# A change to a kernel

A Trainium2 kernel in Tile. Each change is traced through the code before it is run; then its result is given, and at the end why.

## The inputs

From the reference program:

~~~python
D_MODEL = 2048
BATCH = 1
SEQ = 256
DEPTH = 1
MEM_LEN = 256
CONV_WIDTH = 1024
CONV_K = 31
SSM_WIDTH = 1024
SSM_GROUP = 16
SSM_GROUPS = SSM_WIDTH // SSM_GROUP
SSM_STATE = 64
XA_HEADS = 4
XA_HEAD_DIM = D_MODEL // XA_HEADS
D_FF = 5632
FFN_K = 3
EPS = 1e-6
DT_MIN = 1e-3
DT_MAX = 1e-1
IN_COLS = 2 * CONV_WIDTH + SSM_WIDTH + 2 * D_MODEL
kernel_name = "griffin_gated_conformer_s5_hybrid"
_drawn_inputs = setup_inputs
def setup_inputs(seed: int = 0) -> dict:
    key = jax.random.key(seed)
    ks = iter(jax.random.split(key, 40))
    def nrm(shape, scale):
        return jax.random.normal(next(ks), shape, jnp.float32) * scale
    def gain(shape):
        return 1.0 + nrm(shape, 0.02)
    L = DEPTH
    n = jnp.arange(SSM_STATE, dtype=jnp.float32)
    a_re = -0.5 + nrm((L, SSM_GROUPS, SSM_STATE), 0.01)
    a_im = math.pi * n[None, None, :] + nrm((L, SSM_GROUPS, SSM_STATE), 0.01)
    log_dt = jax.random.uniform(next(ks), (L, SSM_GROUPS), jnp.float32,
                                math.log(DT_MIN), math.log(DT_MAX))
    return {
        "x": nrm((BATCH, SEQ, D_MODEL), 1.0),
        "mem": nrm((BATCH, MEM_LEN, D_MODEL), 1.0),
        "mix_norm_g": gain((L, D_MODEL)),
        "w_in": nrm((L, D_MODEL, IN_COLS), D_MODEL ** -0.5),
        "conv_dw_w": nrm((L, CONV_K, CONV_WIDTH), CONV_K ** -0.5),
        "conv_dw_b": nrm((L, CONV_WIDTH), 0.02),
        "conv_ln_g": gain((L, CONV_WIDTH)),
        "conv_ln_b": nrm((L, CONV_WIDTH), 0.02),
        "conv_w_pw": nrm((L, CONV_WIDTH, D_MODEL), CONV_WIDTH ** -0.5),
        "ssm_a_re": a_re,
        "ssm_a_im": a_im,
        "ssm_log_dt": log_dt,
        "ssm_b_re": nrm((L, SSM_GROUPS, SSM_STATE, SSM_GROUP), (2 * SSM_GROUP) ** -0.5),
        "ssm_b_im": nrm((L, SSM_GROUPS, SSM_STATE, SSM_GROUP), (2 * SSM_GROUP) ** -0.5),
        "ssm_c_re": nrm((L, SSM_GROUPS, SSM_GROUP, SSM_STATE), SSM_STATE ** -0.5),
        "ssm_c_im": nrm((L, SSM_GROUPS, SSM_GROUP, SSM_STATE), SSM_STATE ** -0.5),
        "ssm_d": nrm((L, SSM_WIDTH), 1.0),
        "ssm_w_glu": nrm((L, SSM_WIDTH, 2 * D_MODEL), SSM_WIDTH ** -0.5),
        "w_out": nrm((L, D_MODEL, D_MODEL), D_MODEL ** -0.5),
        "xa_norm_g": gain((L, D_MODEL)),
        "mem_norm_g": gain((L, D_MODEL)),
        "xa_w_q": nrm((L, D_MODEL, D_MODEL), D_MODEL ** -0.5),
        "xa_w_kv": nrm((L, D_MODEL, 2 * D_MODEL), D_MODEL ** -0.5),
        "xa_w_o": nrm((L, D_MODEL, D_MODEL), D_MODEL ** -0.5),
        "ffn_norm_g": gain((L, D_MODEL)),
        "ffn_w_up": nrm((L, D_MODEL, 2 * D_FF), D_MODEL ** -0.5),
        "ffn_dw_w": nrm((L, FFN_K, 2 * D_FF), FFN_K ** -0.5),
        "ffn_w_down": nrm((L, D_FF, D_MODEL), D_FF ** -0.5),
        "final_norm_g": gain((D_MODEL,)),
    }
def setup_inputs(seed=0):
    import zlib
    import numpy as np
    out = dict(_drawn_inputs(seed))
    spreads = {}
    factors = {'mix_norm_g': 5.92,
     'conv_dw_b': 4.057,
     'conv_ln_g': 6.924,
     'conv_ln_b': 8.0,
     'ssm_a_re': 8.0,
     'ssm_a_im': 3.495,
     'ssm_log_dt': 3.572,
     'ssm_b_re': 4.967,
     'ssm_b_im': 4.943,
     'ssm_c_re': 4.972,
     'ssm_c_im': 4.917,
     'xa_norm_g': 8.0,
     'mem_norm_g': 8.0,
     'ffn_norm_g': 3.976,
     'final_norm_g': 2.733}
    for name, (base, spread) in spreads.items():
        noise = np.random.default_rng([zlib.crc32(name.encode()), seed]).standard_normal(out[name].shape)
        drawn = base * np.exp(spread * noise) if base else spread * noise
        out[name] = __import__('jax').numpy.asarray(drawn.astype(out[name].dtype))
    for name, factor in factors.items():
        out[name] = (out[name] * factor).astype(out[name].dtype)
    return out
~~~

## The kernel

This version passes the check below.

~~~python
import math
from contextlib import ExitStack
import concourse.bass as bass
import concourse.tile as tile
from concourse import mybir
from concourse._compat import with_exitstack
F32 = mybir.dt.float32
F32R = mybir.dt.float32r
AF = mybir.ActivationFunctionType
ALU = mybir.AluOpType
AX = mybir.AxisListType
PSUM = bass.MemoryType.PSUM
DRAM = bass.MemoryType.DRAM
D = 2048
T = 256
EPS = 1e-6
MAGIC = 12582912.0
TWO_PI = 6.2831850
C1 = 6.28125
C2 = 0.0019353071795864769
PAIRS = (range(0, 6), range(6, 11))
XSCALE = 1.0 / math.sqrt(512.0)
PC = {}
_o = 0
for _n, _w in (("mix_g", 16), ("xa_g", 16), ("mem_g", 16), ("ffn_g", 16), ("fin_g", 16),
               ("cdw", 248), ("cdb", 8), ("lng", 8), ("lnb", 8), ("sd", 8),
               ("a_re", 32), ("a_im", 32), ("ldt", 32), ("fdw", 264)):
    PC[_n] = (_o, _o + _w)
    _o += _w
PCOLS = _o
CCOLS = 128 + 128 + 64
class Body:
    AHEAD = 2
    RAW = 3
    ROOM = 1.5
    def __init__(self, ctx, tc, i, out):
        self.ctx, self.tc, self.i, self.out = ctx, tc, i, out
        nc = self.nc = tc.nc
        self.const = ctx.enter_context(tc.tile_pool(name="const", bufs=1))
        self.wp = ctx.enter_context(tc.tile_pool(name="wp", bufs=1))
        self.xa = ctx.enter_context(tc.tile_pool(name="xa", bufs=1))
        self.sp = ctx.enter_context(tc.tile_pool(name="sp", bufs=1))
        self.mmp = ctx.enter_context(tc.tile_pool(name="mmp", bufs=2, space=PSUM))
        self.axp = ctx.enter_context(tc.tile_pool(name="axp", bufs=4, space=PSUM))
        self.dp = ctx.enter_context(tc.tile_pool(name="dp", bufs=1, space=DRAM))
        self.bg, self.later = [], []
        self.slot = self.loaded = self.prepped = 0
        self.raws, self.split = {}, {}
        self.spare = 0.0
        self.n = 0
        self.plan = self.order()
    def order(self):
        o = []
        def g(w, blocks, kqs):
            o.extend((w, nb, kq) for nb in blocks for kq in kqs)
        k4, k2 = range(4), range(2)
        g("w_in", (4, 5, 2, 0, 3, 1, *range(6, 14)), k4)
        g("xa_w_kv", range(8), k4)
        g("conv_w_pw", range(4), k2)
        for b in range(4):
            g("ssm_w_glu", (4 + b, b), k2)
        g("w_out", range(4), k4)
        g("xa_w_q", range(4), k4)
        g("xa_w_o", (0, 1), range(3))
        g("xa_w_o", (0, 1), (3,))
        g("xa_w_o", (2, 3), k4)
        for pairs in PAIRS:
            for q in pairs:
                g("ffn_w_up", (q, 11 + q), k4)
            g("ffn_w_down", range(4), pairs)
        return o
    def nm(self, s):
        self.n += 1
        return f"{s}_{self.n}"
    def st(self, shape=(128, 4, 256), dt=F32, tag="st", bufs=3):
        return self.sp.tile(list(shape), dt, tag=tag, name=self.nm(tag), bufs=bufs)
    def xc(self):
        return self.st(tag="xc", bufs=2)
    def aux(self):
        return self.axp.tile([128, 512], F32, tag="aux", name=self.nm("aux"))
    def par(self, name, j=0, n=1):
        a = PC[name][0] + j
        return self.prm[:, a:a + n]
    def setup(self):
        nc = self.nc
        self.cst = self.const.tile([128, CCOLS], F32, name="cst")
        self.prm = self.const.tile([128, PCOLS], F32, name="prm")
        self.col = self.const.tile([128, 4], F32, name="col")
        self.ident = self.cst[:, 0:128]
        self.ones = self.cst[:, 128:256]
        self.tv = self.cst[:, 256:320]
        nc.vector.memset(self.col[:, 0:1], EPS)
        nc.vector.memset(self.col[:, 1:2], math.pi / 2)
        self.epsc = self.col[:, 0:1]
        self.hpic = self.col[:, 1:2]
        nc.scalar.activation(self.col[:, 2:3], self.col[:, 0:1], AF.Tanh)
    def defer(self, k, fn, us=0.0):
        self.later.append((self.slot + k, us, fn))
    def spread(self, gen, cost, until):
        self.bg.append([gen, cost, until, 0.0, 0])
        return gen
    def step(self, b):
        try:
            c = next(b[0])
            if c < 0:
                b[4] = self.slot - c
                return 0.0
            b[1] -= c
            b[3] -= c
            return c
        except StopIteration:
            self.bg.remove(b)
            return 0.0
    def pump(self):
        self.spare = min(self.spare, 0.0) + self.ROOM
        for x in [x for x in self.later if x[0] <= self.slot]:
            self.later.remove(x)
            self.spare -= x[1]
            x[2]()
        for b in list(self.bg):
            b[3] += max(b[1], 0.5) / max(1, b[2] - self.slot)
        for b in list(self.bg):
            while b in self.bg and b[3] > 0 and b[4] <= self.slot and self.spare > 0:
                self.spare -= self.step(b)
        self.slot += 1
    def drain(self, g):
        for b in list(self.bg):
            if b[0] is g:
                while b in self.bg:
                    self.step(b)
    def load(self, n):
        while self.loaded < min(n, len(self.plan)):
            w, nb, kq = self.plan[self.loaded]
            raw = self.wp.tile([128, 4, 512], F32, tag="raw", name=self.nm("raw"), bufs=self.RAW)
            if self.loaded == 0:
                for h in range(2):
                    self.nc.sync.dma_start(out=raw[:, 2 * h:2 * h + 2, :], in_=self.i[w][nb, kq][:, 2 * h:2 * h + 2, :])
            else:
                self.nc.sync.dma_start(out=raw, in_=self.i[w][nb, kq])
            self.raws[self.loaded] = raw
            self.loaded += 1
    def prep(self, upto):
        nc = self.nc
        while self.prepped <= upto and self.prepped < 2 * len(self.plan):
            s = self.prepped
            i, h = divmod(s, 2)
            if h == 0:
                self.load(i + self.RAW)
            hi, lo = (self.wp.tile([128, 2, 512], F32R, tag=t, name=self.nm(t), bufs=self.AHEAD + 1) for t in ("hi", "lo"))
            src = self.raws[i][:, 2 * h:2 * h + 2, :]
            nc.scalar.copy(hi, src)
            nc.vector.tensor_sub(lo, src, hi.bitcast(F32))
            self.split[s] = hi, lo
            if h == 1:
                del self.raws[i]
            self.prepped += 1
    def piece(self, w, nb, kq):
        for h in range(2):
            assert self.plan[self.slot // 2] == (w, nb, kq) and self.slot % 2 == h
            self.prep(self.slot + self.AHEAD)
            hi, lo = self.split.pop(self.slot)
            for k in range(2):
                yield 2 * h + k, hi[:, k, :], lo[:, k, :]
            self.pump()
    def mm_piece(self, ps, w, nb, kq, xh, xl, first, last):
        nc = self.nc
        for kt, wh, wl in self.piece(w, nb, kq):
            for ct in range(4):
                o = ps[:, ct // 2, (ct % 2) * 256:(ct % 2) * 256 + 256]
                c = slice(ct * 128, ct * 128 + 128)
                st = first and kt == 0 and ct % 2 == 0
                nc.tensor.matmul(o, wh[:, c], xh[:, kt, :], start=st, stop=False, skip_group_check=True)
                nc.tensor.matmul(o, wh[:, c], xl[:, kt, :], start=False, stop=False, skip_group_check=True)
            for ct in range(4):
                o = ps[:, ct // 2, (ct % 2) * 256:(ct % 2) * 256 + 256]
                c = slice(ct * 128, ct * 128 + 128)
                nc.tensor.matmul(o, wl[:, c], xh[:, kt, :], start=False, stop=last and kt == 3, skip_group_check=True)
    def mm_tile(self):
        return self.mmp.tile([128, 2, 512], F32, tag="mm", name=self.nm("mm"))
    def gemm(self, w, nb, xs, kqs=None, after=None):
        ps = self.mm_tile()
        kqs = list(range(len(xs))) if kqs is None else kqs
        for n, kq in enumerate(kqs):
            self.mm_piece(ps, w, nb, kq, xs[n][0], xs[n][1], n == 0, n == len(kqs) - 1)
            if after is not None:
                after(n)
        return ps.rearrange("p a (b t) -> p (a b) t", b=2)
    def gemm_tok(self, w, nb, xs):
        nc = self.nc
        ps = self.mm_tile()
        for n, (xh, xl) in enumerate(xs):
            for kt, wh, wl in self.piece(w, nb, n):
                for mt in range(2):
                    m = slice(mt * 128, mt * 128 + 128)
                    st = n == 0 and kt == 0
                    nc.tensor.matmul(ps[:, mt, :], xh[:, kt, m], wh, start=st, stop=False)
                    nc.tensor.matmul(ps[:, mt, :], xl[:, kt, m], wh, start=False, stop=False)
                for mt in range(2):
                    m = slice(mt * 128, mt * 128 + 128)
                    nc.tensor.matmul(ps[:, mt, :], xh[:, kt, m], wl, start=False, stop=n == len(xs) - 1 and kt == 3)
        return ps
    def split_tiles(self, pool, tag, c, bufs=1):
        return tuple(pool.tile([128, 4, 256], F32R, tag=f"{tag}{x}{c}", name=self.nm(tag + x), bufs=bufs)
                     for x in "hl")
    def norm_split(self, src, gname, c, hi, lo):
        nc = self.nc
        for j in range(4):
            nc.scalar.activation(hi[:, j, :], src[:, j, :], AF.Copy, scale=self.par(gname, 4 * c + j))
        for j in range(4):
            nc.vector.scalar_tensor_tensor(out=lo[:, j, :], in0=src[:, j, :], scalar=self.par(gname, 4 * c + j),
                                           in1=hi[:, j, :].bitcast(F32), op0=ALU.mult, op1=ALU.subtract)
        self.spare -= 1.6
    def plain_split(self, src, hi, lo):
        self.nc.scalar.copy(hi, src)
        self.nc.vector.tensor_sub(lo, src, hi.bitcast(F32))
        self.spare -= 1.1
    def sq_acc(self, src, acc, first):
        nc = self.nc
        if first:
            nc.scalar.activation(acc, src, AF.Square)
        else:
            sq = self.st()
            nc.scalar.activation(sq, src, AF.Square)
            self.defer(1, lambda: nc.vector.tensor_add(acc, acc, sq), 1.1)
    def acc_tile(self):
        return self.sp.tile([128, 4, 256], F32, tag="acc", name=self.nm("acc"), bufs=1)
    def rs_tile(self):
        return self.sp.tile([128, 256], F32, tag="rs", name=self.nm("rs"), bufs=3)
    def fold(self, acc):
        nc = self.nc
        nc.vector.tensor_add(acc[:, 0:2, :], acc[:, 0:2, :], acc[:, 2:4, :])
        nc.vector.tensor_add(acc[:, 0, :], acc[:, 0, :], acc[:, 1, :])
        return acc[:, 0, :]
    def colsum(self, s):
        ps = self.aux()
        self.nc.tensor.matmul(ps[:, 0:256], self.ones, s, start=True, stop=True)
        return ps[:, 0:256]
    def root(self, ps, n, rs):
        nc = self.nc
        sd = self.rs_tile()
        nc.scalar.activation(sd, ps, AF.Sqrt, scale=1.0 / n, bias=self.epsc)
        nc.vector.reciprocal(rs, sd)
    def rs_later(self, acc, n, at):
        rs = self.rs_tile()
        box = []
        self.defer(at[0], lambda: self.fold(acc), 1.0)
        self.defer(at[1], lambda: box.append(self.colsum(acc[:, 0, :])))
        self.defer(at[2], lambda: self.root(box[0], n, rs), 1.7)
        return rs
    def bc4(self, rs):
        return rs.unsqueeze(1).to_broadcast([128, 4, 256])
    def scaled(self, out, ps, rs):
        self.nc.vector.tensor_tensor(out=out, in0=ps, in1=self.bc4(rs), op=ALU.mult)
        self.spare -= 1.2
    def store(self, dst, src, k=1):
        self.defer(k, lambda: self.nc.sync.dma_start(out=dst, in_=src))
    def ssm_prep(self, P):
        nc, par = self.nc, self.par
        v = nc.vector
        W = P.tile([128, 32, 32], F32, tag="co", name="ssw", bufs=1)
        k = [0]
        def new():
            k[0] += 1
            return W[:, k[0] - 1, :]
        def new4():
            k[0] += 4
            return W[:, k[0] - 4:k[0], :]
        ar, dt, va, th, f, t0, t1 = (new() for _ in range(7))
        ai = par("a_im", 0, 32)
        nc.scalar.activation(dt, par("ldt", 0, 32), AF.Exp)
        v.tensor_scalar(ar, par("a_re", 0, 32), -1e-4, None, ALU.min)
        yield -1
        v.tensor_mul(va, dt, ar)
        v.tensor_mul(th, dt, ai)
        v.tensor_scalar(t0, th, 1.0 / (2 * math.pi), MAGIC, ALU.mult, ALU.add)
        v.tensor_scalar(t0, t0, MAGIC, None, ALU.subtract)
        v.scalar_tensor_tensor(out=t1, in0=t0, scalar=-C1, in1=th, op0=ALU.mult, op1=ALU.add)
        v.scalar_tensor_tensor(out=t1, in0=t0, scalar=-C2, in1=t1, op0=ALU.mult, op1=ALU.add)
        v.tensor_scalar(f, t1, 1.0 / (2 * math.pi), None, ALU.mult)
        yield 0.8
        fk = P.tile([128, 4, 32], F32, name="fk")
        mg = P.tile([128, 4, 32], F32, name="mg")
        vk, rk = new4(), new4()
        for q in range(4):
            v.tensor_scalar(fk[:, q, :], f, float(q + 1), None, ALU.mult)
            v.tensor_scalar(vk[:, q, :], va, float(q + 1), None, ALU.mult)
        v.tensor_scalar(rk, fk, MAGIC, MAGIC, ALU.add, ALU.subtract)
        v.tensor_sub(fk, fk, rk)
        yield 1.0
        yield -1
        th2, sh = new(), new()
        sn, cs = new4(), new4()
        nc.scalar.activation(mg, vk, AF.Exp)
        nc.scalar.activation(th2, va, AF.Tanh, scale=0.5)
        nc.scalar.activation(sh, fk[:, 0, :], AF.Sin, scale=TWO_PI / 2)
        nc.scalar.activation(sn, fk, AF.Sin, scale=TWO_PI)
        nc.scalar.activation(cs, fk, AF.Abs)
        nc.scalar.activation(cs, cs, AF.Sin, scale=-TWO_PI, bias=self.hpic)
        yield -2
        v.tensor_mul(sn, sn, mg)
        v.tensor_mul(cs, cs, mg)
        self.r4, self.f4 = mg[:, 3, :], fk[:, 3, :]
        nr, den, zr, zi = (new() for _ in range(4))
        v.tensor_scalar(t0, th2, -1.0, 1.0, ALU.mult, ALU.add)
        v.reciprocal(t0, t0)
        v.tensor_mul(t0, t0, th2)
        v.tensor_mul(t1, sh, sh)
        v.tensor_mul(t1, t1, mg[:, 0, :])
        v.tensor_sub(nr, t0, t1)
        v.tensor_scalar(nr, nr, 2.0, None, ALU.mult)
        yield 1.3
        ni = sn[:, 0, :]
        v.tensor_mul(den, ar, ar)
        v.tensor_mul(t0, ai, ai)
        v.tensor_add(den, den, t0)
        v.reciprocal(den, den)
        v.tensor_mul(t0, nr, ar)
        v.tensor_mul(t1, ni, ai)
        v.tensor_add(t0, t0, t1)
        v.tensor_mul(zr, t0, den)
        v.tensor_mul(t0, ni, ar)
        v.tensor_mul(t1, nr, ai)
        v.tensor_sub(t0, t0, t1)
        v.tensor_mul(zi, t0, den)
        yield 1.5
        self.apr, self.api, self.apn = (P.tile([128, 32, 3], F32, name=x) for x in ("apr", "api", "apn"))
        self.zpr, self.zpi = (P.tile([128, 32, 5], F32, name=x) for x in ("zpr", "zpi"))
        for q in range(3):
            v.tensor_copy(self.apr[:, :, 2 - q], cs[:, q, :])
            v.tensor_copy(self.api[:, :, 2 - q], sn[:, q, :])
        v.tensor_scalar(self.apn, self.api, -1.0, None, ALU.mult)
        v.tensor_copy(self.zpr[:, :, 0], zr)
        v.tensor_copy(self.zpi[:, :, 0], zi)
        yield 1.0
        for q in range(4):
            a, b = cs[:, q, :], sn[:, q, :]
            v.tensor_mul(t0, zr, a)
            v.tensor_mul(t1, zi, b)
            v.tensor_sub(self.zpr[:, :, q + 1], t0, t1)
            v.tensor_mul(t0, zr, b)
            v.tensor_mul(t1, zi, a)
            v.tensor_add(self.zpi[:, :, q + 1], t0, t1)
            yield 0.7
    def ssm_tiles(self, P):
        nc = self.nc
        self.bp = P.tile([128, 2, 4, 4, 32], F32, name="bp")
        self.ca = [P.tile([128, 2, 4, 5, 32], F32, name=f"ca{x}") for x in range(2)]
        self.tp = [P.tile([128, 4, 4, 32], F32, name=f"tp{x}") for x in range(2)]
        self.xx = P.tile([128, 2, 4, 64], F32, name="xx")
        self.rr = P.tile([128, 4, 64], F32, name="rr")
        for t in [self.bp, self.xx, self.rr] + self.ca + self.tp:
            nc.gpsimd.memset(t, 0.0)
    def ssm(self, P):
        nc = self.nc
        v = nc.vector
        B4 = [128, 4, 64]
        raws, bt = {}, {}
        def load(b):
            raws[b] = P.tile([128, 4, 4, 16], F32, tag="bcraw", name=self.nm("bcraw"), bufs=2)
            nc.sync.dma_start(out=raws[b], in_=self.i["bc"][b])
        def prod(b, pw, x, n):
            m = P.tile([128, 4, 5, 16], F32, tag="cm", name=self.nm("cm"), bufs=2)
            o = m[:, :, 0:n, :]
            v.tensor_tensor(out=o, in0=pw[:, 4 * b:4 * b + 4, :].unsqueeze(3).to_broadcast([128, 4, n, 16]),
                            in1=x.unsqueeze(2).to_broadcast([128, 4, n, 16]), op=ALU.mult)
            return o
        def put(dst, x, y, f):
            for g in range(2):
                h = slice(64 * g, 64 * g + 64)
                f(dst[h, :, :, 16 * g:16 * g + 16], x[h], y[h])
        def setup_b(b):
            br, bi = raws[b][:, 0], raws[b][:, 1]
            for g in range(2):
                h = slice(64 * g, 64 * g + 64)
                nc.scalar.copy(self.bp[h, 0, :, 3, 16 * g:16 * g + 16], br[h])
                nc.scalar.mul(self.bp[h, 1, :, 3, 16 * g:16 * g + 16], bi[h], -1.0)
            put(self.bp[:, 0, :, 0:3], prod(b, self.apr, br, 3), prod(b, self.api, bi, 3), v.tensor_sub)
            yield 1.1
            put(self.bp[:, 1, :, 0:3], prod(b, self.apn, br, 3), prod(b, self.apr, bi, 3), v.tensor_sub)
            yield 1.1
        def setup_c(b):
            cr, ci = raws[b][:, 2], raws[b][:, 3]
            ca = self.ca[b % 2]
            x, y = prod(b, self.zpr, cr, 5), prod(b, self.zpi, ci, 5)
            yield 0.8
            put(ca[:, 0], x, y, v.tensor_sub)
            yield 0.8
            x, y = prod(b, self.zpr, ci, 5), prod(b, self.zpi, cr, 5)
            yield 0.8
            put(ca[:, 1], x, y, v.tensor_add)
            yield 0.8
        def turn_b(b):
            ps = [self.aux() for _ in range(2)]
            for ri in range(2):
                for p in range(4):
                    nc.tensor.transpose(ps[ri][:, p * 128:p * 128 + 128], self.bp[:, ri, p].rearrange("p i c -> p (i c)"), self.ident)
            yield -1
            bt[b] = P.tile([128, 2, 4, 128], F32, tag="bt", name=self.nm("bt"), bufs=1)
            for ri in range(2):
                nc.scalar.copy(bt[b][:, ri], ps[ri].rearrange("p (q s) -> p q s", q=4))
        def direct(b):
            ca, tp = self.ca[b % 2], self.tp[b % 2]
            ps = self.aux()
            for p in range(4):
                for ri in range(2):
                    nc.tensor.matmul(ps[:, p * 32:p * 32 + 32], self.bp[:, ri, p].rearrange("p i c -> p (i c)"),
                                     ca[:, ri, p, 0, :], start=ri == 0, stop=ri == 1)
            yield -1
            gs = P.tile([128, 4, 32], F32, tag="gs", name=self.nm("gs"), bufs=2)
            nc.scalar.copy(gs, ps[:, 0:128].rearrange("p (q c) -> p q c", q=4))
            yield -1
            for j in range(4):
                nc.sync.dma_start(out=tp[0:32 * (j + 1), :, j, :], in_=gs[32 * (3 - j):128, :, :])
        load(0)
        load(1)
        yield -3
        yield from setup_b(0)
        yield from setup_c(0)
        yield -1
        yield from turn_b(0)
        yield from direct(0)
        for b in range(8):
            p4 = slice(4 * b, 4 * b + 4)
            nxt = b + 1 < 8
            ph, rd = (P.tile(B4, F32, tag=t, name=self.nm(t), bufs=1) for t in ("ph", "rd"))
            sn, cs = (P.tile(B4, F32, tag=t, name=self.nm(t), bufs=1) for t in ("tsn", "tcs"))
            v.tensor_tensor(out=ph, in0=self.tv.unsqueeze(1).to_broadcast(B4),
                            in1=self.f4[:, p4].unsqueeze(2).to_broadcast(B4), op=ALU.mult)
            v.tensor_scalar(rd, ph, MAGIC, MAGIC, ALU.add, ALU.subtract)
            v.tensor_sub(ph, ph, rd)
            yield 0.9
            if nxt:
                yield from setup_b(b + 1)
            nc.scalar.activation(sn, ph, AF.Sin, scale=TWO_PI)
            nc.scalar.activation(rd, ph, AF.Abs)
            nc.scalar.activation(cs, rd, AF.Sin, scale=-TWO_PI, bias=self.hpic)
            nc.scalar.copy(self.rr[:, :, 1:64], self.r4[:, p4].unsqueeze(2).to_broadcast([128, 4, 63]))
            bu = self.aux()
            for ri in range(2):
                for p in range(4):
                    o = ri * 256 + p * 64
                    nc.tensor.matmul(bu[:, o:o + 64], bt[b][:, ri, p, :], self.up[:, 4 * b + p, :], start=True, stop=True)
            yield -2
            bu2 = bu.rearrange("p (r t) -> p r t", r=2)
            csb = cs.rearrange("p q t -> p (q t)").unsqueeze(1).to_broadcast([128, 2, 256])
            snb = sn.rearrange("p q t -> p (q t)").unsqueeze(1).to_broadcast([128, 2, 256])
            t1, t2, bb, ww = (P.tile([128, 2, 256], F32, tag=t, name=self.nm(t), bufs=1) for t in ("t1", "t2", "bb", "ww"))
            v.tensor_mul(t1, bu2, csb)
            v.tensor_mul(t2, bu2, snb)
            yield 1.3
            v.tensor_sub(bb[:, 0], t1[:, 0], t2[:, 1])
            v.tensor_add(bb[:, 1], t1[:, 1], t2[:, 0])
            yield 0.7
            rf = self.rr.rearrange("p q t -> p (q t)")
            for ri in range(2):
                v.tensor_tensor_scan(ww[:, ri], rf, bb[:, ri], 0.0, ALU.mult, ALU.add)
            yield 1.2
            if nxt:
                yield from turn_b(b + 1)
            v.tensor_mul(t1, ww, csb)
            v.tensor_mul(t2, ww, snb)
            yield 1.2
            q4 = lambda x: x.rearrange("p (q t) -> p q t", q=4)[:, :, 0:63]
            v.tensor_add(self.xx[:, 0, :, 1:64], q4(t1[:, 0]), q4(t2[:, 1]))
            v.tensor_sub(self.xx[:, 1, :, 1:64], q4(t1[:, 1]), q4(t2[:, 0]))
            yield 0.7
            if nxt:
                yield from setup_c(b + 1)
            else:
                yield -1
            ca, tp = self.ca[b % 2], self.tp[b % 2]
            yps = self.aux()
            for p in range(4):
                o = yps[:, p * 64:p * 64 + 64]
                nc.tensor.matmul(o, tp[:, p].rearrange("p j c -> p (j c)"), self.up[:, 4 * b + p, :], start=True, stop=False)
                for ri in range(2):
                    nc.tensor.matmul(o, ca[:, ri, p, 1:5, :].rearrange("p j c -> p (j c)"), self.xx[:, ri, p, :], start=False, stop=ri == 1)
            yield -1
            ys = P.tile(B4, F32, tag="ys", name=self.nm("ys"), bufs=2)
            nc.scalar.copy(ys, yps[:, 0:256].rearrange("p (q t) -> p q t", q=4))
            yield -1
            for j in range(4):
                nc.sync.dma_start(out=self.yd[b, :, j, :].rearrange("(q c) t -> c q t", q=4), in_=ys[32 * j:32 * j + 32])
            if nxt:
                yield from direct(b + 1)
                if b + 2 < 8:
                    load(b + 2)
    def gelu(self, P):
        nc = self.nc
        gh = P.tile([128, 8, 256], F32R, tag="h", name="gh", bufs=1)
        gl = P.tile([128, 8, 256], F32R, tag="co", name="gl", bufs=1)
        self.gs = [(gh[:, 4 * c:4 * c + 4, :], gl[:, 4 * c:4 * c + 4, :]) for c in range(2)]
        for c in range(2):
            u, y = self.xc(), self.xc()
            nc.sync.dma_start(out=u, in_=self.ud[512 * c:512 * c + 512].rearrange("(k p) i t -> p k (i t)", p=128))
            nc.sync.dma_start(out=y, in_=self.yd[4 * c:4 * c + 4].rearrange("k p i t -> p k (i t)"))
            yield -2
            for k in range(4):
                nc.vector.scalar_tensor_tensor(out=y[:, k, :], in0=u[:, k, :], scalar=self.par("sd", 4 * c + k), in1=y[:, k, :],
                                               op0=ALU.mult, op1=ALU.add)
            yield 1.6
            for k in range(4):
                nc.scalar.activation(u[:, k, :].rearrange("p (t i) -> p i t", i=4),
                                     y[:, k, :].rearrange("p (i t) -> p i t", i=4), AF.Gelu_apprx_tanh)
            nc.scalar.copy(self.gs[c][0], u)
            yield -1
            nc.vector.tensor_sub(self.gs[c][1], u, self.gs[c][0].bitcast(F32))
            yield 1.2
    def conv(self, P):
        nc = self.nc
        v = nc.vector
        co = P.tile([128, 8, 256], F32, tag="co", name="co", bufs=1)
        for k in range(8):
            for j in range(31):
                w = self.cw[:, k * 31 + j:k * 31 + j + 1]
                if j == 0:
                    v.tensor_scalar(co[:, k, :], self.h[:, k, 0:256], w, self.par("cdb", k), ALU.mult, ALU.add)
                else:
                    v.scalar_tensor_tensor(out=co[:, k, :], in0=self.h[:, k, j:j + 256], scalar=w, in1=co[:, k, :],
                                           op0=ALU.mult, op1=ALU.add)
                yield 0.4
        t = self.st()
        v.tensor_add(t, co[:, 0:4, :], co[:, 4:8, :])
        yield 1.1
        s = self.fold(t)
        yield 1.0
        yield -1
        ps = self.colsum(s)
        yield -1
        mb = self.rs_tile()
        nc.scalar.mul(mb, ps, 1.0 / 1024)
        yield -1
        sq = []
        for c in range(2):
            x = co[:, 4 * c:4 * c + 4, :]
            v.tensor_sub(x, x, self.bc4(mb))
            yield 1.1
            yield -1
            sq.append(self.st())
            nc.scalar.activation(sq[c], x, AF.Square)
        yield -1
        v.tensor_add(sq[0], sq[0], sq[1])
        yield 1.1
        s = self.fold(sq[0])
        yield 1.0
        yield -1
        ps = self.colsum(s)
        yield -1
        rs = self.rs_tile()
        self.root(ps, 1024, rs)
        yield 1.7
        ch = P.tile([128, 8, 256], F32R, tag="ch", name="ch", bufs=1)
        cl = P.tile([128, 8, 256], F32R, tag="cl", name="cl", bufs=1)
        self.cs = [(ch[:, 4 * c:4 * c + 4, :], cl[:, 4 * c:4 * c + 4, :]) for c in range(2)]
        for c in range(2):
            x = co[:, 4 * c:4 * c + 4, :]
            v.tensor_mul(x, x, self.bc4(rs))
            yield 1.1
            t = self.st()
            for k in range(4):
                nc.scalar.activation(t[:, k, :], x[:, k, :], AF.Silu, scale=self.par("lng", 4 * c + k),
                                     bias=self.par("lnb", 4 * c + k))
            nc.scalar.copy(self.cs[c][0], t)
            yield -1
            v.tensor_sub(self.cs[c][1], t, self.cs[c][0].bitcast(F32))
            yield 1.1
    def mix(self):
        nc, i = self.nc, self.i
        v = nc.vector
        with self.tc.tile_pool(name="p1", bufs=1) as P:
            ng = PC["cdw"][0]
            nc.sync.dma_start(out=self.prm[:, 0:ng], in_=i["prm"][:, 0:ng])
            xs, xr = [], []
            acc = self.acc_tile()
            def load_x(c):
                x = self.xc() if c < 2 else self.st()
                nc.sync.dma_start(out=x, in_=i["x"][:, 4 * c:4 * c + 4, :])
                xr.append(x)
            def split_x(c):
                xs.append(self.split_tiles(self.xa, "a", c))
                self.norm_split(xr[c], "mix_g", c, *xs[c])
            load_x(0)
            self.load(1)
            load_x(1)
            self.load(2)
            load_x(2)
            nc.sync.dma_start(out=self.cst, in_=i["cst"])
            load_x(3)
            split_x(0)
            self.prep(1)
            nc.sync.dma_start(out=self.prm[:, ng:], in_=i["prm"][:, ng:])
            self.sq_acc(xr[0], acc, True)
            split_x(1)
            self.ssm_tiles(P)
            h = self.h = P.tile([128, 8, 286], F32, tag="h", name="h", bufs=1)
            nc.gpsimd.memset(h[:, :, 0:30], 0.0)
            def first(n):
                if n == 0:
                    self.sq_acc(xr[1], acc, False)
                    split_x(2)
                if n == 1:
                    self.sq_acc(xr[2], acc, False)
                    split_x(3)
                    self.sq_acc(xr[3], acc, False)
                    self.rs_at = self.rs_later(acc, D, (2, 3, 3))
            self.cw = P.tile([128, 248], F32, name="cw")
            self.up = P.tile([128, 32, 64], F32, name="up")
            ud = self.ud = self.dp.tile([1024, 4, 64], F32, name="ud")
            self.yd = self.dp.tile([8, 128, 4, 64], F32, name="yd")
            rs1 = P.tile([128, 256], F32, name="rs1")
            def put_u(b, ub):
                db = ud[512 * b:512 * b + 512]
                self.store(db.rearrange("(k p) i t -> p k (i t)", p=128), ub)
                for q in range(4):
                    self.store(self.up[32 * q:32 * q + 32, 16 * b:16 * b + 16, :], db[:, q, :].rearrange("(q c) t -> c q t", c=32), 4)
            for b in range(2):
                ps = self.gemm("w_in", 4 + b, xs, range(4), after=first if b == 0 else None)
                if b == 0:
                    v.tensor_copy(rs1, self.rs_at)
                    v.tensor_scalar(self.cw, self.par("cdw", 0, 248), 0.5, None, ALU.mult)
                    prep = self.spread(self.ssm_prep(P), 9.0, 18)
                ub = self.st()
                for k in range(4):
                    v.tensor_tensor(out=ub[:, k, :].rearrange("p (i t) -> p t i", i=4),
                                    in0=ps[:, k, :].rearrange("p (t i) -> p t i", i=4),
                                    in1=rs1.rearrange("p (t i) -> p t i", i=4), op=ALU.mult)
                self.spare -= 1.6
                put_u(b, ub)
            ssm = None
            for b in range(2):
                ps = self.gemm("w_in", 2 + b, xs)
                if b == 0:
                    self.drain(prep)
                    ssm = self.spread(self.ssm(P), 96.0, 176)
                th = self.st()
                self.scaled(th, ps, rs1)
                nc.scalar.activation(th, th, AF.Tanh, scale=0.5)
                ps = self.gemm("w_in", b, xs)
                a = self.st()
                self.scaled(a, ps, rs1)
                v.scalar_tensor_tensor(out=h[:, 4 * b:4 * b + 4, 30:286], in0=th, scalar=1.0, in1=a, op0=ALU.add, op1=ALU.mult)
                self.spare -= 1.1
            conv = self.spread(self.conv(P), 114.0, 166)
            gd = self.dp.tile([8, 128, 1024], F32, name="gd")
            ms, mr = [], []
            def load_m(c):
                mr.append(self.xc())
                nc.sync.dma_start(out=mr[c], in_=i["mem"][:, 4 * c:4 * c + 4, :])
            def split_m(c):
                ms.append(self.split_tiles(self.xa, "a", c))
                self.norm_split(mr[c], "mem_g", c, *ms[c])
                self.sq_acc(mr[c], macc, c == 0)
                if c + 2 < 4:
                    self.defer(1, lambda: load_m(c + 2))
            macc = self.acc_tile()
            for b in range(8):
                if b == 7:
                    load_m(0)
                    load_m(1)
                ps = self.gemm("w_in", 6 + b, xs, after=(lambda n: split_m(n - 1) if n else None) if b == 7 else None)
                g = self.st()
                self.scaled(g, ps, rs1)
                nc.scalar.activation(g, g, AF.Tanh, scale=0.5)
                self.store(gd[b], g.rearrange("p k t -> p (k t)"))
            self.kd = self.dp.tile([4, 128, 1024], F32, name="kd")
            self.vd = self.dp.tile([4, 128, 1024], F32, name="vd")
            rsc = P.tile([128, 4], F32, name="rsc")
            box = []
            def mem_cols():
                pc = self.aux()
                for mt in range(2):
                    nc.tensor.matmul(pc[:, 2 * mt:2 * mt + 2], macc[:, 0, mt * 128:mt * 128 + 128], self.ones[:, 0:2], start=True, stop=True)
                box.append(pc)
            def mem_root():
                nc.scalar.activation(rsc, box[0][:, 0:4], AF.Sqrt, scale=1.0 / D, bias=self.epsc)
                v.reciprocal(rsc, rsc)
            def mem_last(n):
                if n == 0:
                    split_m(3)
                    box2.append(self.rs_later(macc, D, (2, 3, 4)))
                    self.defer(3, mem_cols)
                    self.defer(4, mem_root)
            box2 = []
            for b in range(4):
                ps = self.gemm("xa_w_kv", b, ms, range(4), after=mem_last if b == 0 else None)
                t = self.st()
                self.scaled(t, ps, box2[0])
                self.store(self.kd[b], t.rearrange("p k t -> p (k t)"))
            for b in range(4):
                ps = self.gemm_tok("xa_w_kv", 4 + b, ms)
                t = self.st([128, 2, 512])
                for mt in range(2):
                    nc.scalar.activation(t[:, mt, :], ps[:, mt, :], AF.Copy, scale=rsc[:, 2 * mt:2 * mt + 1])
                self.store(self.vd[b], t.rearrange("p k t -> p (k t)"))
            self.drain(conv)
            gelu = self.spread(self.gelu(P), 6.0, 190)
            def load_g(b):
                g = P.tile([128, 4, 256], F32, tag="gt", name=self.nm("gt"), bufs=1)
                nc.sync.dma_start(out=g, in_=gd[b].rearrange("p (k t) -> p k t", k=4))
                return g
            ts = []
            g = load_g(0)
            for b in range(4):
                ps = self.gemm("conv_w_pw", b, self.cs)
                t = self.xa.tile([128, 4, 256], F32, tag=f"al{b}", name=self.nm("t1"), bufs=1)
                v.scalar_tensor_tensor(out=t, in0=g, scalar=1.0, in1=ps, op0=ALU.add, op1=ALU.mult)
                self.spare -= 1.2
                ts.append(t)
                g = load_g(b + 1)
            self.drain(ssm)
            self.drain(gelu)
            self.m = []
            for b in range(4):
                ps = self.gemm("ssm_w_glu", 4 + b, self.gs)
                tg = self.st()
                nc.scalar.activation(tg, ps, AF.Tanh, scale=0.5)
                ps = self.gemm("ssm_w_glu", b, self.gs)
                v.scalar_tensor_tensor(out=tg, in0=tg, scalar=1.0, in1=ps, op0=ALU.add, op1=ALU.mult)
                v.scalar_tensor_tensor(out=tg, in0=g, scalar=1.0, in1=tg, op0=ALU.add, op1=ALU.mult)
                v.scalar_tensor_tensor(out=tg, in0=ts[b], scalar=2.0, in1=tg, op0=ALU.mult, op1=ALU.add)
                self.spare -= 3.5
                if b < 3:
                    g = load_g(5 + b)
                hl = self.split_tiles(self.xa, "a", b)
                self.plain_split(tg, *hl)
                self.m.append(hl)
    def resid(self, b, gname, acc, hl):
        x = self.res[:, 4 * b:4 * b + 4, :]
        if hl is not None:
            self.norm_split(x, gname, b, *hl)
        self.sq_acc(x, acc, b == 0)
    def attend(self, A, xs, rs):
        nc = self.nc
        v = nc.vector
        kv, qs, sm, os_, pts, pvs = {}, {}, {}, {}, {}, {}
        def t4(tag, dt=F32R, shape=(128, 4, 256), bufs=2):
            return A.tile(list(shape), dt, tag=tag, name=self.nm(tag), bufs=bufs)
        def load(h):
            k = self.xc()
            nc.sync.dma_start(out=k, in_=self.kd[h].rearrange("p (k t) -> p k t", k=4))
            kv[h] = t4("kh"), t4("kl")
            self.defer(2, lambda: self.plain_split(k, *kv[h]))
        def loadv(h):
            x = self.xc()
            nc.sync.dma_start(out=x, in_=self.vd[h].rearrange("p (k t) -> p k t", k=4))
            hl = t4("vh", bufs=1), t4("vl", bufs=1)
            self.defer(2, lambda: self.plain_split(x, *hl))
            kv[h] += tuple(y.rearrange("p a t -> p (a t)").rearrange("p (m n) -> p m n", m=2) for y in hl)
        def query(h, after=None):
            ps = self.gemm("xa_w_q", h, xs, after=after)
            q = self.st()
            self.scaled(q, ps, rs)
            qs[h] = t4("qh"), t4("ql")
            self.plain_split(q, *qs[h])
        def score(h):
            kh, kl = kv[h][:2]
            qh, ql = qs[h]
            ps = self.aux()
            for tt in range(2):
                s = slice(tt * 128, tt * 128 + 128)
                for kt in range(4):
                    o = ps[:, tt * 256:tt * 256 + 256]
                    nc.tensor.matmul(o, qh[:, kt, s], kh[:, kt, :], start=kt == 0 and tt == 0, stop=False, skip_group_check=True)
                    nc.tensor.matmul(o, qh[:, kt, s], kl[:, kt, :], start=False, stop=False, skip_group_check=True)
                    nc.tensor.matmul(o, ql[:, kt, s], kh[:, kt, :], start=False, stop=kt == 3, skip_group_check=True)
            sm[h] = ps
        def soft1(h):
            ps = sm[h]
            c = A.tile([128, 8], F32, tag="cc", name=self.nm("cc"), bufs=2)
            v.tensor_reduce(c[:, 0:2], ps.rearrange("p (a m) -> p a m", a=2), AX.X, ALU.max)
            v.tensor_scalar(c[:, 2:4], c[:, 0:2], -XSCALE, None, ALU.mult)
            p = t4("p", F32, (128, 2, 256), 1)
            for tt in range(2):
                nc.scalar.activation(p[:, tt, :], ps[:, tt * 256:tt * 256 + 256], AF.Exp, scale=XSCALE,
                                     bias=c[:, 2 + tt:3 + tt], accum_out=c[:, 4 + tt:5 + tt])
            sm[h] = p, c
        def soft2(h):
            p, c = sm[h]
            v.reciprocal(c[:, 6:8], c[:, 4:6])
            for tt in range(2):
                v.tensor_scalar(p[:, tt, :], p[:, tt, :], c[:, 6 + tt:7 + tt], None, ALU.mult)
        def turn(h):
            pt = pts[h] = self.aux()
            for mt in range(2):
                for tt in range(2):
                    o = mt * 256 + tt * 128
                    nc.tensor.transpose(pt[:, o:o + 128], sm[h][0][:, tt, mt * 128:mt * 128 + 128], self.ident)
        def psplit(h):
            ph, pl = (t4(x, shape=(128, 2, 256), bufs=1) for x in ("pth", "ptl"))
            self.plain_split(pts[h].rearrange("p (a t) -> p a t", a=2), ph, pl)
            pts[h] = ph, pl
        def mixv(h):
            vh, vl = kv[h][2:]
            ph, pl = pts[h]
            pvs[h] = [self.aux(), self.aux()]
            for half in range(2):
                ps = pvs[h][half]
                for hh in range(2):
                    ht = half * 2 + hh
                    s = slice(ht * 128, ht * 128 + 128)
                    o = ps[:, hh * 256:hh * 256 + 256]
                    for mt in range(2):
                        nc.tensor.matmul(o, vh[:, mt, s], ph[:, mt, :], start=mt == 0 and hh == 0, stop=False, skip_group_check=True)
                        nc.tensor.matmul(o, vh[:, mt, s], pl[:, mt, :], start=False, stop=False, skip_group_check=True)
                        nc.tensor.matmul(o, vl[:, mt, s], ph[:, mt, :], start=False, stop=mt == 1, skip_group_check=True)
        def osplit(h):
            os_[h] = self.split_tiles(self.xa, "a", h)
            for half in range(2):
                self.plain_split(pvs[h][half].rearrange("p (a t) -> p a t", a=2), os_[h][0][:, 2 * half:2 * half + 2, :],
                                 os_[h][1][:, 2 * half:2 * half + 2, :])
        def head(h, at):
            self.defer(1, lambda: loadv(h))
            for k, fn, us in zip(at, (score, soft1, soft2, turn, psplit, mixv, osplit), (0, 0.8, 0.6, 0, 0, 0, 0)):
                self.defer(k, lambda fn=fn: fn(h), us)
        w = "xa_w_o"
        pss = {}
        def outp(b, kq):
            if kq == 0:
                pss[b] = self.mm_tile()
            self.mm_piece(pss[b], w, b, kq, os_[kq][0], os_[kq][1], kq == 0, kq == 3)
            if kq == 3:
                done(b, pss[b].rearrange("p a (b t) -> p (a b) t", b=2))
        acc = self.acc_tile()
        xs2 = []
        def done(b, ps):
            x = self.res[:, 4 * b:4 * b + 4, :]
            v.tensor_add(x, ps, x)
            self.spare -= 1.2
            hl = self.split_tiles(self.xb, "b", b)
            xs2.append(hl)
            self.resid(b, "ffn_g", acc, hl)
        def nxt(h):
            def f(n):
                if n == 1:
                    load(h)
            return f
        slow = (2, 4, 5, 6, 7, 8, 10)
        load(0)
        for h in range(4):
            query(h, nxt(h + 1) if h < 3 else None)
            head(h, slow if h < 3 else (1, 2, 3, 4, 5, 7, 8))
        for b in (0, 1):
            for k in range(3):
                outp(b, k)
        outp(0, 3)
        outp(1, 3)
        for b in (2, 3):
            for k in range(4):
                outp(b, k)
        return xs2, self.rs_later(acc, D, (2, 3, 4))
    def ffn(self, F, xs, rs):
        nc = self.nc
        v = nc.vector
        buf = [[F.tile([128, 4, 258], F32, name=f"up{a}{b}") for b in range(2)] for a in range(2)]
        for a in buf:
            for t in a:
                nc.gpsimd.memset(t[:, :, 0:2], 0.0)
        def taps(c, u, s, q, ks):
            for k in ks:
                for tap in (1, 2):
                    v.scalar_tensor_tensor(out=c[:, k, :], in0=u[:, k, tap:tap + 256], scalar=self.par("fdw", (44 * s + 4 * q + k) * 3 + tap),
                                           in1=c[:, k, :], op0=ALU.mult, op1=ALU.add)
        def gate(cv, hl):
            v.tensor_mul(cv[1], cv[0], cv[1])
            self.plain_split(cv[1], *hl)
        acc = self.acc_tile()
        for pairs in PAIRS:
            act = []
            for q in pairs:
                cv = []
                for s in range(2):
                    ps = self.gemm("ffn_w_up", 11 * s + q, xs)
                    u = buf[s][q % 2]
                    self.scaled(u[:, :, 2:258], ps, rs)
                    c = F.tile([128, 4, 256], F32, tag=f"cv{s}", name=self.nm("cv"), bufs=2)
                    for k in range(4):
                        nc.scalar.activation(c[:, k, :], u[:, k, 0:256], AF.Copy, scale=self.par("fdw", (44 * s + 4 * q + k) * 3))
                    self.defer(1, lambda c=c, u=u, s=s, q=q: taps(c, u, s, q, (0, 1)), 1.6)
                    self.defer(2, lambda c=c, u=u, s=s, q=q: taps(c, u, s, q, (2, 3)), 1.6)
                    cv.append(c)
                n = len(act)
                hl = self.split_tiles(self.xa, "a", n) if n < 4 else self.split_tiles(F, "f", n)
                self.defer(3, lambda c=cv[0]: nc.scalar.activation(c, c, AF.Silu))
                self.defer(4, lambda cv=cv, hl=hl: gate(cv, hl), 1.2)
                act.append(hl)
            last = pairs[-1] == 10
            for b in range(4):
                ps = self.gemm("ffn_w_down", b, act, list(pairs))
                x = self.res[:, 4 * b:4 * b + 4, :]
                v.tensor_add(x, ps, x)
                self.spare -= 1.2
                if last:
                    self.resid(b, None, acc, None)
                    for k in range(4):
                        nc.scalar.activation(x[:, k, :], x[:, k, :], AF.Copy, scale=self.par("fin_g", 4 * b + k))
        while self.later:
            self.slot += 1
            self.pump()
        s = self.fold(acc)
        rs = self.rs_tile()
        self.root(self.colsum(s), D, rs)
        for b in range(4):
            x = self.res[:, 4 * b:4 * b + 4, :]
            v.tensor_mul(x, x, self.bc4(rs))
            nc.sync.dma_start(out=self.out[:, 4 * b:4 * b + 4, :], in_=x)
    def run(self):
        with self.tc.manual_schedule():
            self.whole()
    def whole(self):
        nc, i = self.nc, self.i
        v = nc.vector
        self.setup()
        self.mix()
        with self.tc.tile_pool(name="p2", bufs=1) as P2:
            self.res = P2.tile([128, 16, 256], F32, name="res")
            self.xb = P2
            acc = self.acc_tile()
            xs = []
            for b in range(4):
                x0 = self.xc()
                nc.sync.dma_start(out=x0, in_=i["x"][:, 4 * b:4 * b + 4, :])
                ps = self.gemm("w_out", b, self.m)
                x = self.res[:, 4 * b:4 * b + 4, :]
                v.scalar_tensor_tensor(out=x, in0=ps, scalar=0.25, in1=x0, op0=ALU.mult, op1=ALU.add)
                self.spare -= 1.2
                hl = self.split_tiles(P2, "b", b)
                self.resid(b, "xa_g", acc, hl)
                xs.append(hl)
            rs = self.rs_later(acc, D, (2, 3, 4))
            with self.tc.tile_pool(name="pa", bufs=1) as A:
                xs, rs = self.attend(A, xs, rs)
            with self.tc.tile_pool(name="pf", bufs=1) as F:
                self.ffn(F, xs, rs)
@with_exitstack
def trunk_kernel(ctx: ExitStack, tc: tile.TileContext, ins, out):
    Body(ctx, tc, ins, out).run()
def _pieces(w):
    import numpy as np
    k, n = w.shape
    return np.ascontiguousarray(w.reshape(k // 512, 4, 128, n // 512, 512).transpose(3, 0, 2, 1, 4))
def _cols(a):
    a = a.reshape(-1, a.shape[-1])
    return a.reshape(a.shape[0], -1, 128).transpose(2, 1, 0).reshape(128, -1)
def _layout(inputs):
    import numpy as np
    z = {k: np.asarray(v) for k, v in inputs.items()}
    d = {}
    for k in ("w_in", "conv_w_pw", "ssm_w_glu", "w_out", "xa_w_q", "xa_w_kv", "xa_w_o", "ffn_w_up", "ffn_w_down"):
        d[k] = _pieces(z[k][0])
    for k in ("x", "mem"):
        d[k] = np.ascontiguousarray(z[k][0].T.reshape(16, 128, 256).transpose(1, 0, 2))
    def pairs(a):
        return a.reshape(32, 128).T
    ldt = np.repeat(z["ssm_log_dt"][0][:, None], 64, axis=1)
    d["prm"] = np.ascontiguousarray(np.concatenate([
        _cols(z["mix_norm_g"]), _cols(z["xa_norm_g"]), _cols(z["mem_norm_g"]), _cols(z["ffn_norm_g"]), _cols(z["final_norm_g"][None]),
        _cols(z["conv_dw_w"][0]), _cols(z["conv_dw_b"]), _cols(z["conv_ln_g"]), _cols(z["conv_ln_b"]), _cols(z["ssm_d"]),
        pairs(z["ssm_a_re"][0]), pairs(z["ssm_a_im"][0]), pairs(ldt), _cols(z["ffn_dw_w"][0])], axis=1))
    bc = []
    for k in ("ssm_b_re", "ssm_b_im", "ssm_c_re", "ssm_c_im"):
        a = z[k][0]
        if k[4] == "c":
            a = a.transpose(0, 2, 1)
        bc.append(a.reshape(8, 4, 128, 16))
    d["bc"] = np.ascontiguousarray(np.stack(bc).transpose(1, 3, 0, 2, 4))
    cst = np.zeros((128, CCOLS), np.float32)
    cst[:, 0:128] = np.eye(128)
    cst[:, 128:256] = 1.0
    cst[:, 256:320] = np.arange(64) - 32
    d["cst"] = cst
    return d
def kernel(**inputs):
    import numpy as np
    import concourse.bacc as bacc
    from concourse.bass_utils import run_bass_kernel_spmd
    d = _layout(inputs)
    nc = bacc.Bacc("TRN2", target_bir_lowering=False, num_devices=1)
    arrays, ins = {}, {}
    for k, a in d.items():
        arrays[f"in_{k}_dram"] = a
        ins[k] = nc.dram_tensor(f"in_{k}_dram", a.shape, mybir.dt.from_np(a.dtype), kind="ExternalInput").ap()
    out = nc.dram_tensor("out_dram", (128, 16, 256), F32, kind="ExternalOutput").ap()
    with tile.TileContext(nc) as tc:
        trunk_kernel(tc, ins, out)
    r = run_bass_kernel_spmd(nc, [arrays], core_ids=[0])
    o = r.results[0]["out_dram"]
    return np.ascontiguousarray(o.transpose(2, 1, 0).reshape(1, 256, 2048))
~~~

## The check

Each version is built for the chip and then run in the instruction-level simulator with its race detector on. The run must end, and the outputs must be finite and agree with the reference within bounds. A version can fail by a data race, a semaphore race, a deadlock, NaN or inf, wrong values, a read of memory that it has not written, or a refusal by the build. The simulator fills memory that was never written with NaN and refuses most reads of bytes that still belong to an earlier tile. Tile gives a tile its slot at its first write; tiles of one tag take their slots in the order in which the code first writes them, while other ready work may be reordered; a deadlock over slots is found when the kernel is built.

## Change 1, to the kernel above

~~~diff
--- before.py
+++ after.py
@@ -32,7 +32,7 @@
 class Body:
     AHEAD = 2
     RAW = 3
-    ROOM = 1.5
+    ROOM = 1.9
     def __init__(self, ctx, tc, i, out):
         self.ctx, self.tc, self.i, self.out = ctx, tc, i, out
         nc = self.nc = tc.nc
@@ -119,7 +119,7 @@
             x[2]()
         for b in list(self.bg):
             b[3] += max(b[1], 0.5) / max(1, b[2] - self.slot)
-        for b in list(self.bg):
+        for b in sorted(self.bg, key=lambda b: b[2]):
             while b in self.bg and b[3] > 0 and b[4] <= self.slot and self.spare > 0:
                 self.spare -= self.step(b)
         self.slot += 1
@@ -640,7 +640,7 @@
                 self.scaled(a, ps, rs1)
                 v.scalar_tensor_tensor(out=h[:, 4 * b:4 * b + 4, 30:286], in0=th, scalar=1.0, in1=a, op0=ALU.add, op1=ALU.mult)
                 self.spare -= 1.1
-            conv = self.spread(self.conv(P), 114.0, 166)
+            conv = self.spread(self.conv(P), 114.0, 150)
             gd = self.dp.tile([8, 128, 1024], F32, name="gd")
             ms, mr = [], []
             def load_m(c):
~~~

### Trace

1. The diff, in order.
- `ROOM = 1.9`: work allowance per `pump`, formerly 1.5.
- `sorted(self.bg, key=lambda b: b[2])`: generators step in deadline order. Conv (150) now precedes ssm (176), formerly first by insertion.
- Conv deadline 166 becomes 150. Only emission order moves. Touched indirectly: tags `st`, `rs`, `aux`, `co`, `h`, and DRAM tile `yd`. No shape or operand changes.

2. Slots: each plan piece is two slots. `w_in` covers 0 to 112, `xa_w_kv` 112 to 176, `conv_w_pw` 176 to 192. Ssm is spread at 24, conv at 48, gelu at 176 with deadline 190.

3. Does the earlier conv tail overfill `st` (three buffers)? Its peak is `sq[0]` and `sq[1]`. A K or V block adds one `t`, whose store is emitted by the second following pump. That makes three; the mem squares around 106 to 115 precede the tail. This closes.

4. `rs` has three buffers. The K scale can live to 144 while the tail runs. `mb` dies at the second subtraction, then `sd` and `rs` follow: three live. `aux` needs two for ssm and one for conv, out of four; `mem_cols` and its colsum come near slot 117, before the tail. `co` and `h` pass to gelu only after `self.drain(conv)`. All close.

5. Who writes `yd` before gelu reads it? Ssm's step after `ys` writes `yd[b]`. Gelu reads `yd[4 * c:4 * c + 4]`, and nothing drains ssm before `gelu = self.spread(...)` at 176; `self.drain(ssm)` stands at 192. So the order hangs on pacing.

6. Ssm work: 5.4 at setup, 11.4 for each of b=0..6, 6.0 for b=7. A full b also has waits of 2, 1, 1, 1, 1, 1. Before slot 48 the allowance is about 0.63 per slot, leaving ssm in `setup_c(1)` with 15.2 spent.

7. Slots 48 to 104: conv takes 114/102 = 1.12 per pump first, so about 0.78 remains, and `min(self.spare, 0.0)` discards unused credit during ssm waits. Each eighth slot charges 1.2. By hand, b=1 runs about 55 to 80, b=2 about 80 to 104.

8. Slots 104 to 118: four `norm_split` cost 6.4, three deferred adds 3.3, one `scaled` 1.2, the root chain 2.7, together 13.6 of 26.6. Conv falls about 5 behind, then takes nearly the whole 1.9 until about 131. Ssm stays in b=3 near its first wait. Conv's tail ends near 150, and b=4 starts around 147 to 149.

9. Alone at 1.9 per pump, a full b still needs about 11 slots: pumps for 0.9+1.1, 1.1, two of waiting, 1.3+0.7, 1.2, 1.2+0.7, three 0.8 steps, one 0.8, then `yps`, `ys`, and `direct`. So b=4 ends near 158, b=5 near 169, b=6 near 180. The last takes 7 or 8 more, putting the `yd[7]` stores near 187 to 190.

10. Gelu gains 6/14 = 0.43 at 176. It loads c=0 then; `yd[0:4]` is already written, so that half is safe. Its 1.6 step falls near 178, its 1.2 near 180, and its balance turns positive again at 182. Ssm sorts first and may use up `spare` through 184, but its zero-cost `yield -1` leaves credit. The c=1 loads are emitted at about 182 to 185.

11. Could a tracked dependency save this read? The writes of `yd[7]` come later in emission order, so the tracked relation is a write after a read. The load takes never-written DRAM bytes. On a chip they would pass through `scalar_tensor_tensor` and `Gelu_apprx_tanh` into `self.gs`, used by every `ssm_w_glu` product. Formerly ssm was stepped first, at its own 0.63 rate, so its end fell near 176.

12. Weighing: tags, banks and spaces hold. The certain-looking fault is `yd` read some three to five slots early. The hand pacing carries an error of a few slots, so a pass remains possible. The forecast is NaN from the unwritten part of `yd`, reaching the output.

Verdict before the run: it produces NaN or inf (chance of passing: 42 in 100).

### Result

The version produced NaN or inf.

~~~text
NonfiniteError: yd_153 has 32768 nan elements, 25%
~~~

## Trying a fix

Steps 5 and 9 to 11 found this: `yd_153` is read before its producer is emitted. One gelu load covers 131072 elements, so 32768, or 25%, is one block, likely `yd[7]`. Gelu must wait for ssm's end; pacing cannot guarantee it.

~~~diff
--- before.py
+++ after.py
@@ -486,5 +486,5 @@
                 if b + 2 < 8:
                     load(b + 2)
-    def gelu(self, P):
+    def gelu(self, P, ssm):
         nc = self.nc
         gh = P.tile([128, 8, 256], F32R, tag="h", name="gh", bufs=1)
@@ -492,4 +492,6 @@
         self.gs = [(gh[:, 4 * c:4 * c + 4, :], gl[:, 4 * c:4 * c + 4, :]) for c in range(2)]
         for c in range(2):
+            while any(b[0] is ssm for b in self.bg):
+                yield -1
             u, y = self.xc(), self.xc()
             nc.sync.dma_start(out=u, in_=self.ud[512 * c:512 * c + 512].rearrange("(k p) i t -> p k (i t)", p=128))
@@ -694,5 +696,5 @@
                 self.store(self.vd[b], t.rearrange("p k t -> p (k t)"))
             self.drain(conv)
-            gelu = self.spread(self.gelu(P), 6.0, 190)
+            gelu = self.spread(self.gelu(P, ssm), 6.0, 190)
             def load_g(b):
                 g = P.tile([128, 4, 256], F32, tag="gt", name=self.nm("gt"), bufs=1)
~~~

Gelu now emits no `yd` load until ssm has left `self.bg`, so every block's stores come earlier in program order and are tracked. `self.drain(ssm)` precedes `self.drain(gelu)`, so the wait ends. Tile counts are unchanged; more gelu work may gather at 192, using two `xc` buffers in order. A fault hidden behind the NaN remains possible, but the other reads have their own drains. Chance of passing: 91 in 100.

The patched version passed the check.

The pass bears out the cure, but the wait gives more order than needed: c=0 reads only blocks 0 to 3, yet waits for all of ssm, so its overlap with ssm's tail is lost. `self.drain(ssm)` before gelu's spread would also put the stores first (not run). False: "the other reads have their own drains"; `gd`, `kd` and `vd` rest on deferred stores. The patched version was not run on a chip.

## Why change 1 failed

The rule comes from the code: a DRAM tile's stores must be emitted before its load for Tile to track a read after a write. The passing kernel had the same unguarded lines, protected only by pacing, in which ssm was stepped before conv in insertion order.

A chip would be harmed too (not run): the load would fetch whatever bytes DRAM held and feed them to `self.gs`.

The trace in hindsight. Steps 5 and 9 to 11 decided it. Recounted and right: 5.4, 11.4 and 6.0 of ssm work, 15.2 spent by slot 48, 1.12 for conv, 13.6 of 26.6, and gelu's credit turning positive at 182.

The figure "three to five slots early" in step 12 does not follow from steps 9 and 10: loads at 182 to 185 against stores at 187 to 190 give two to eight. Step 9 is false in "two of waiting": after `yield -2` at slot s, `b[4]` is s + 2, so only one pump is skipped; its figure of about 11 slots for a full b stands.

The block timings of steps 7 to 9, and the end "near 176" in step 11, are hand estimates of pacing. The failing run settles the doubt left in step 12: one block was missing, which fits blocks 4 to 6 being stored in time. Neither run confirms the exact slots, and since the patched version guards both halves, its pass does not show which load failed.

To carry over. When a change alters the pacing or step order of background generators, check every tile that one generator writes and other code reads for something other than pacing, such as a drain, wait or counter, that puts the writes first in emission order.
